# A change to a kernel

A Trainium2 kernel in raw Bass. Each change is traced through the code before it is run; then its result is given, and at the end why.

## The inputs

From the reference program:

~~~python
D_MODEL = 2048
BATCH = 1
SEQ = 256
DEPTH = 1
DEC_BATCH = 8
DEC_SEQ = 1
PAST_LEN = 2048
PAGE_SIZE = 128
D_RNN = D_MODEL
RNN_BLOCKS = 16
RNN_BW = D_RNN // RNN_BLOCKS
LRU_C = 8.0
CONV_W = 4
SSM_EXPAND = 2
D_SSM = SSM_EXPAND * D_MODEL
SSM_HEAD_DIM = 64
SSM_HEADS = D_SSM // SSM_HEAD_DIM
SSM_GROUPS = 8
SSM_STATE = 128
SSM_CHUNK = 128
D_XBC = D_SSM + 2 * SSM_GROUPS * SSM_STATE
MOE_GROUPS = 4
MOE_EXPERTS_PER_GROUP = 4
N_EXPERTS = MOE_GROUPS * MOE_EXPERTS_PER_GROUP
MOE_TOPK = 2
D_EXPERT = 512
EPS = 1e-6
IN_SIZES = (D_RNN, D_RNN, D_SSM, D_XBC, SSM_HEADS, D_MODEL, D_MODEL)
D_IN = sum(IN_SIZES)
IN_SPLITS = [int(v) for v in np.cumsum(IN_SIZES)[:-1]]
kernel_name = "griffin_ssd_hier_moe_step"
~~~

The reference program's inputs, by name, type and shape:

~~~text
x_prompt: float32 [1, 256, 2048]
x_sample: float32 [8, 1, 2048]
state_rglru_conv: float32 [1, 8, 3, 2048]
state_rglru_h: float32 [1, 8, 2048]
state_ssd_conv: float32 [1, 8, 3, 6144]
state_ssd_h: float32 [1, 8, 64, 64, 128]
norm_mix: float32 [1, 2048]
w_in: float32 [1, 2048, 18496]
conv_rnn_w: float32 [1, 4, 2048]
conv_rnn_b: float32 [1, 2048]
lru_wa: float32 [1, 16, 128, 128]
lru_ba: float32 [1, 16, 128]
lru_wx: float32 [1, 16, 128, 128]
lru_bx: float32 [1, 16, 128]
lru_lambda: float32 [1, 2048]
conv_ssd_w: float32 [1, 4, 6144]
conv_ssd_b: float32 [1, 6144]
dt_bias: float32 [1, 64]
a_log: float32 [1, 64]
d_skip: float32 [1, 64]
norm_ssd: float32 [1, 4096]
w_up_rnn: float32 [1, 2048, 2048]
w_up_ssd: float32 [1, 4096, 2048]
w_out: float32 [1, 2048, 2048]
norm_ffn: float32 [1, 2048]
w_route_group: float32 [1, 2048, 4]
b_route_group: float32 [1, 4]
w_route_expert: float32 [1, 2048, 16]
b_route_expert: float32 [1, 16]
w_exp_gate: float32 [1, 16, 2048, 512]
w_exp_up: float32 [1, 16, 2048, 512]
w_exp_down: float32 [1, 16, 512, 2048]
norm_final: float32 [2048]
~~~

## The kernel

This version passes the check below. Parts that the changes do not touch are left out, as marked.

~~~python
from contextlib import ExitStack
import concourse.bass as bass
# ... lines 3 to 8 stand in the diff
D = 2048
ND = D // P
SEQ = 256
NB = 8
T = SEQ + NB
CH = 128
HEADS, HD, NS, GROUPS = 64, 64, 128, 8
HG = HEADS // GROUPS
D_SSM = HEADS * HD
D_XBC = D_SSM + 2 * GROUPS * NS
NX = D_XBC // P
# ... lines 20 to 25 stand in the diff
S0 = HIST + SEQ
RX, RY, Z, XBC = 0, D, 2 * D, 2 * D + D_SSM
DT = XBC + D_XBC
# ... lines 29 to 31 left out
V_LAM, V_NSSD, V_FFN, V_FIN, V_CSB, V_CSW = 128, 144, 176, 192, 208, 256
NV = V_CSW + TAPS * NX
FIRST = ND
# ... lines 35 to 39 left out
MOE_SLAB, MOE_ROUND = 52, 88
RNN_EVENTS = [("r0", 0), ("r1", 1), ("r2", 2), ("r3", 3), ("i0", 0), ("i1", 1), ("i2", 2), ("i3", 3)]
SSD_EVENTS = [("G", 0), ("cs0", 1), ("cs1", 2), ("cs2", 1), ("cs3", 2), ("btok", 0), ("sd", 3),
# ... lines 43 to 49 stand in the diff
        self.start = before.end if before else 0
        self.bank_start = list(before.bank_end) if before else [0] * 4
        self.index = {n: k for k, (n, _) in enumerate(events)}
        self.bank = dict(events)
        self.per_bank = [sum(b == k for _, b in events) for k in range(4)]
        self.end = self.start + repeats * len(events)
        self.bank_end = [s + repeats * n for s, n in zip(self.bank_start, self.per_bank)]
    def full(self, name, it=0):
        return it * len(self.events) + (self.start + self.index[name] + 1)
    def earlier(self, name, it=0):
        b, k = self.bank[name], self.index[name]
        return it * self.per_bank[b] + (self.bank_start[b] + sum(x == b for _, x in self.events[:k]))
SETUP = Events([("vec", 0), ("hr", 1), ("hs0", 2), ("hs1", 3), ("hs2", 0), ("ss1", 1), ("dt", 2),
                ("dtt", 3), ("tot", 0)])
# ... lines 64 to 73 stand in the diff
def build_program(nc, a, o):
    w_in = a["w_in"][0].rearrange("(k p) n -> p k n", p=P)
    w_upr = a["w_up_rnn"][0].rearrange("(s k p) n -> s p k n", p=P, k=4)
# ... lines 77 to 79 left out
    w_up = a["w_exp_up"][0].rearrange("e (k p) n -> e p k n", p=P)
    w_down = a["w_exp_down"][0].rearrange("e (k p) n -> e p k n", p=P)
# ... lines 82 to 85 left out
    with ExitStack() as ctx:
        def sb(name, *free):
            return ctx.enter_context(nc.sbuf_tensor(name, [P, *free], F32))
        def sem(name):
            return ctx.enter_context(nc.semaphore(name))
        ring = sb("ring", 4, 4, 512)
        xn = sb("xn", ND, T)
        big = sb("big", 3 * ND * T)
        part = [big[:, k * ND * T:(k + 1) * ND * T] for k in range(3)]
        acc_rnn, acc_ssd, bc = [p.rearrange("p (t n) -> p t n", n=T) for p in part]
        vec = sb("vec", NV)
# ... lines 97 to 101 left out
        ident = sb("ident", P)
        ones = sb("ones", P)
        mask = sb("mask", P)
        eps = sb("eps", 1)
        c8 = sb("c8", 2, ND)
        d_col = sb("d_col", HEADS // 2)
        cs_tok = sb("cs_tok", 2, HEADS)
        wts = sb("wts", 5, HEADS)
        dt_f = sb("dt_f", T)
# ... lines 111 to 196 stand in the diff
        tile_done = sem("tile_done")
        acc_free = [sem(f"acc_free{j}") for j in range(4)]
        side_full = sem("side_full")
        side_free = [sem(f"side_free{j}") for j in range(4)]
        barrier = sem("barrier")
        x_landed, small_landed = sem("x_landed"), sem("small_landed")
        dtw_landed, lru_landed = sem("dtw_landed"), sem("lru_landed")
        h_landed = [sem(f"h_landed{q}") for q in range(4)]
        h_stored = [sem(f"h_stored{q}") for q in range(4)]
        hf_stored, stored = sem("hf_stored"), sem("stored")
        consts = sem("consts")
        sq_ready, root_ready, xn_ready = sem("sq_ready"), sem("root_ready"), sem("xn_ready")
# ... lines 209 to 214 stand in the diff
                                                     sem("y_ready"))
        h_stashed = sem("h_stashed")
        bc_ready = sem("bc_ready")
        cur_ready = sem("cur_ready")
        diffed, ecs_ready, cts_ready = sem("diffed"), sem("ecs_ready"), sem("cts_ready")
        exp_ready, m_ready, gt_ready = sem("exp_ready"), sem("m_ready"), sem("gt_ready")
        tok_ready, bcb_ready, bcs_ready = sem("tok_ready"), sem("bcb_ready"), sem("bcs_ready")
        xs_ready, xdts_ready, u_ready = sem("xs_ready"), sem("xdts_ready"), sem("u_ready")
        h_new, xd_ready, st_ready, hf_ready = sem("h_new"), sem("xd_ready"), sem("st_ready"), sem("hf_ready")
# ... lines 224 to 231 stand in the diff
        def meet(eng, n):
            eng.drain().then_inc(barrier, 1)
            eng.wait_ge(barrier, ENG * n)
        @block.sync
        def _(sp):
# ... lines 237 to 242 left out
            def row_chunk(slab, q, w, i):
                chunk(slab, q, w[bass.ds(i, 1), :, :, 512 * q:512 * q + 512].squeeze(0)
                      if not isinstance(i, int) else w[i, :, :, 512 * q:512 * q + 512])
            def e_chunk(slab, q, w, e):
                chunk(slab, q, w[bass.ds(e, 1), :, 4 * q:4 * q + 4, :].squeeze(0)
                      if not isinstance(e, int) else w[e, :, 4 * q:4 * q + 4, :])
# ... lines 249 to 321 left out
                    k_chunk(j + OUT_SLAB, q, w_out, j * 512)
            sp.wait_ge(barrier, ENG * 5)
            sp.dma_start(wr[:, :, 0:4], a["w_route_group"][0].rearrange("(k p) n -> p k n", p=P)).then_inc(wr_landed, 16)
# ... lines 325 to 343 stand in the diff
            sp.wait_ge(stored, 128)
            sp.wait_ge(hf_stored, 16 * GROUPS)
            for q in range(4):
                sp.wait_ge(h_stored[q], 16 * GROUPS)
        @block.tensor
        def _(pe):
            def event(table, name, it=0):
                b = table.bank[name]
                wait_pos(pe, side_free[b], table.earlier(name, it))
                return side[b]
# ... lines 354 to 362 left out
            def k_slab(slab, rnd, rhs):
                for q in range(4):
                    k_chunk(slab, rnd, q, rhs)
            def row_chunk(slab, rnd, q, rhs):
                pe.wait_ge(landed[q], slab * 16 + 16)
                for j in range(4):
                    wait_pos(pe, acc_free[j], rnd + q)
                    for k in range(4):
                        mm = pe.matmul(acc[j][:, 0:T], ring[:, q, k, j * P:(j + 1) * P], rhs[:, k, :],
                                       start=(k == 0), stop=(k == 3))
                    mm.then_inc(tile_done, 1)
            def norm_sum(table, name, squares, n, count):
                pe.wait_ge(sq_ready, count)
                b = event(table, name)
                for k in range(n):
                    mm = pe.matmul(b[:, 0:T], ones[:, :], squares[:, k, :], start=(k == 0), stop=(k == n - 1))
                mm.then_inc(side_full, 1)
# ... lines 380 to 569 left out
            pe.wait_ge(wr_landed, 64)
            b = event(ROUTE, "logit")
            for b2, n in ((0, P), (1, P), (2, NB)):
                for k in range(ND):
# ... lines 574 to 612 stand in the diff
            return eng.tensor_copy(dst, src)
        def states_stored(eng):
            for q in range(4):
                eng.wait_ge(h_stored[q], 16 * GROUPS)
            eng.wait_ge(hf_stored, 16 * GROUPS)
        def rows_out(eng, k):
            eng.wait_ge(side_full, ROWS.full(f"row{k}"))
            b = ROWS.bank[f"row{k}"]
            if k < 12:
                dst, n = row_s[0:27, k * 512:(k + 1) * 512], 27
            elif k < 16:
                dst, n = row_r[0:27, (k - 12) * 512:(k - 11) * 512], 27
            else:
# ... lines 626 to 635 stand in the diff
            def acc_wait(slab, j):
                act.wait_ge(tile_done, slab * 16 + (FIRST + 12 + j + 1))
# ... lines 638 to 646 left out
            def squares(dst, src, n):
                for k in range(4):
                    act.activation(dst[:, 4 * k:4 * k + 4, :], src[:, 4 * k:4 * k + 4, :], ACT.Square)
                act.drain().then_inc(sq_ready, 1)
            def root(table, name, n, it=0):
                act.wait_ge(side_full, table.full(name, it))
                act.activation(rs[:, :], side[table.bank[name]][:, 0:T], ACT.Sqrt, bias=eps[:, 0:1],
                               scale=1.0 / n).then_inc(side_free[table.bank[name]], 1)
                act.drain().then_inc(root_ready, 1)
# ... lines 656 to 774 left out
            meet(act, 4)
            meet(act, 5)
# ... lines 777 to 798 stand in the diff
        def _(dve):
            def acc_wait(slab, q, j):
                dve.wait_ge(tile_done, slab * 16 + (FIRST + 4 * q + j + 1))
            def free(table, name):
# ... lines 803 to 830 left out
            def add_round(slab, q, dst):
                for j in range(4):
# ... lines 833 to 840 stand in the diff
                    dve.scalar_tensor_tensor(dst[:, t, :], src[:, t, :], gain(t), rs[:, :], ALU.mult, ALU.mult)
            def softplus(dst, v, u, e, r, s2, p, wait):
                dve.scalar_tensor_tensor(u, v, -1.0, v, ALU.mult, ALU.max).then_inc(dve_step, 1)
                dve.wait_ge(act_step, wait)
# ... lines 845 to 1074 left out
            def tt(out, x, y, op):
                dve.drain()
                return dve.tensor_tensor(out, x, y, op)
# ... lines 1078 to 1121 left out
            dve.drain()
            dve.tensor_reduce(m2[:, :, 0:1], esm, AX.X, ALU.max)
            tt(oh2, esm, wide(m2), ALU.is_equal)
# ... lines 1125 to 1131 stand in the diff
            dve.tensor_reduce(m1[:, :, 1:2], tmp, AX.X, ALU.add)
            dve.drain()
            dve.tensor_scalar(m1[:, :, 1:2], m1[:, :, 1:2], 1.0, None, ALU.add)
# ... lines 1135 to 1137 left out
            dve.reciprocal(m1[:, :, 0:1], m1[:, :, 0:1])
            tt(tmp, tmp, oh1, ALU.add)
# ... lines 1140 to 1169 stand in the diff
        @block.gpsimd
        def _(pool):
# ... lines 1172 to 1178 left out
            pool.affine_select(out=ident[:, :], in_=ident[:, :], compare_op=ALU.not_equal, fill=1.0, base=0,
                               pattern=[[-1, P]], channel_multiplier=1).then_inc(consts, 1)
            pool.affine_select(out=mask[:, :], in_=mask[:, :], compare_op=ALU.is_ge, fill=0.0, base=0,
                               pattern=[[1, P]], channel_multiplier=-1).then_inc(consts, 1)
# ... lines 1183 to 1248 left out
            with pool.Fori(0, OUT_N) as j:
                pool.wait_ge(tile_done, j * 16 + (FIRST + 16 * OUT_SLAB))
                pool.tensor_copy(xtile[:, 0:2, :], xtok[:, 0:2, bass.ds(j * 512, 512)])
# ... lines 1252 to 1261 stand in the diff
        "conv_ssd_w", "conv_ssd_b", "dt_bias", "a_log", "d_skip", "norm_ssd", "w_up_rnn", "w_up_ssd", "w_out",
        "norm_ffn", "w_route_group", "b_route_group", "w_route_expert", "b_route_expert",
        "w_exp_gate", "w_exp_up", "w_exp_down", "norm_final"]
# ... lines 1265 to 1284 left out
~~~

## The check

Each version is built for the chip and then run in the instruction-level simulator with its race detector on. The run must end, and the outputs must be finite and agree with the reference within bounds. A version can fail by a data race, a semaphore race, a deadlock, NaN or inf, wrong values, a read of memory that it has not written, or a refusal by the build. The simulator fills memory that was never written with NaN and refuses most reads of bytes that still belong to an earlier tile. The race detector takes semaphore waits and drains, with what follows from them, as order. Queue order serves between TensorE's matmuls and transposes, except in the row-tile case below; on another engine it does not order a compute instruction's write after an earlier compute instruction's read, whatever the distance. It also counts as data races, when nothing orders them, two engines on one PSUM bank and 32-partition quadrant, reads included; two matmuls from different row tiles of one tiling mode into one bank and quadrant; and two Pool instructions in which different Q7 cores both read or both write the same 16 partitions, the cores being counted from each operand's start partition. A wait on an engine's compute instruction covers its earlier compute instructions. Most reads of SBUF or PSUM bytes last written under another tensor's name are refused, padding included.

## Change 1, to the kernel above

~~~diff
--- before.py
+++ after.py
@@ -3,6 +3,7 @@
 from concourse import mybir
 from concourse.alu_op_type import AluOpType as ALU
 F32 = mybir.dt.float32
+F32R = mybir.dt.float32r
 ACT = mybir.ActivationFunctionType
 AX = mybir.AxisListType
 P = 128
@@ -20,6 +21,10 @@
 TAPS = 4
 HIST = TAPS - 1
 EXPERTS, EG, FE = 16, 4, 512
+SLOTS = 64
+PAIRS = EXPERTS // 2
+MAX_ROUNDS = -(-T // SLOTS)
+ROUND_SLABS = 3 * EXPERTS
 EPS = 1e-6
 XPW = HIST + SEQ + NB * TAPS
 CVW = XPW - HIST
@@ -43,7 +48,7 @@
               ("Bb0", 0), ("Bb1", 3), ("Cb0", 1), ("Cb1", 2), ("xt0", 0), ("xt1", 3),
               ("st0", 1), ("hf", 2), ("y0", 0), ("y1", 3), ("gn", 1)]
 ROW_EVENTS = [(f"row{k}", k % 4) for k in range(20)]
-OUTT_EVENTS = [(f"o{k}", k % 4) for k in range(12)]
+OUTT_EVENTS = [(f"o{k}", (k + 1) % 4) for k in range(12)]
 class Events:
     def __init__(self, events, before=None, repeats=1):
         self.events, self.repeats = events, repeats
@@ -64,10 +69,17 @@
 RNN = Events(RNN_EVENTS, SETUP, RNN_N)
 SSD = Events(SSD_EVENTS, RNN, SSD_N)
 ROWS = Events(ROW_EVENTS, SSD)
-ROUTE = Events([("ss2", 0), ("logit", 1), ("combt", 2)], ROWS)
-MOE = Events([("cb", 3)], ROUTE, EXPERTS)
-FINAL = Events([("ss3", 0)], MOE)
-OUTT = Events(OUTT_EVENTS, FINAL)
+ROUTE = Events([("ss2", 0), ("logit", 1), ("rank", 2)] + [(f"xt{k}", k % 4) for k in range(12)], ROWS)
+SCATTER = [(f"Y{k}", k) for k in range(4)] + [(f"S{k}", k % 4) for k in range(ND)]
+GATHER = [("ga0", 2), ("gb0", 3), ("ga1", 0), ("gb1", 1)]
+MOE_BEGIN = Events([("ga0", 0), ("gb0", 1), ("ga1", 2), ("gb1", 3)], ROUTE)
+MOE_FIRST = Events([("spread", 0)] + GATHER, MOE_BEGIN)
+MOE_MID = Events(SCATTER + [("spread", 0)] + GATHER, MOE_FIRST, PAIRS - 2)
+MOE_LAST = Events(SCATTER + [("spread", 0)], MOE_MID)
+MOE_END = Events(SCATTER, MOE_LAST)
+ROUND_EVENTS = MOE_END.end - ROUTE.end
+ROUND_BANK = [x - y for x, y in zip(MOE_END.bank_end, ROUTE.bank_end)]
+FINAL = Events([("ss3", 0)] + OUTT_EVENTS)
 def wait_pos(eng, sem, value):
     if not (isinstance(value, int) and value <= 0):
         eng.wait_ge(sem, value)
@@ -111,86 +123,86 @@
         cs_f = sb("cs_f", SEQ)
         sd_f = sb("sd_f", 2 * NB)
         rs = sb("rs", T)
-        used = (4 * 4 * 512 + ND * T * 4 + NV + ND * 32 + ND * 27 + NX * 27 + ND * 9
-                + 3 * P + 1 + 2 * ND + 32 + 7 * HEADS + T + SEQ + 2 * NB + T)
-        work = sb("work", 53000 - used)
-        size = 53000 - used
-        class Area:
-            def __init__(self, at=0):
-                self.at = at
-            def take(self, *free):
-                n = 1
-                for f in free:
-                    n *= f
-                assert self.at + n <= size, (self.at + n, size)
-                v = work[:, self.at:self.at + n]
-                self.at += n
-                if len(free) == 2:
-                    v = v.rearrange("p (a b) -> p a b", b=free[1])
-                if len(free) == 3:
-                    v = v.rearrange("p (a b c) -> p a b c", b=free[1], c=free[2])
-                return v
-        common = Area()
-        xp = common.take(4, XPW)
-        cv = common.take(4, CVW)
-        cx = common.take(4, T)
-        s = Area(common.at)
-        vrow = s.take(4, P)
-        hrow_r = s.take(D)
-        hrow_s = s.take(D_XBC)
-        sq = s.take(ND, T)
-        dtw = s.take(ND, HEADS)
+        class Scope(ExitStack):
+            def take(self, name, *free, dt=F32):
+                return self.enter_context(nc.sbuf_tensor(name, [P, *free], dt))
+        mixer = Scope()
+        xp = mixer.take("xp", 4, XPW)
+        cv = mixer.take("cv", 4, CVW)
+        cx = mixer.take("cx", 4, T)
+        yv = cv[:, :, 0:T]
+        with Scope() as s:
+            vrow = s.take("vrow", 4, P)
+            hrow_r = s.take("hrow_r", D)
+            hrow_s = s.take("hrow_s", D_XBC)
+            sq = s.take("sq", ND, T)
+            dtw = s.take("dtw", ND, HEADS)
+            sm_u, sm_e, sm_r, sm_s, sm_p = [s.take(f"sm{k}", T) for k in range(5)]
+            dt_b, a_neg, d_bc = s.take("dt_b", 1), s.take("a_neg", 1), s.take("d_bc", HEADS)
+            dt_tok, tot, dg = s.take("dt_tok", 2, HEADS), s.take("tot", 2, HEADS), s.take("dg", 2, HEADS)
+            lm = s.take("lm", 5, ND)
         xtok0 = big[:, ND * T:ND * T + 3 * D].rearrange("p (b n) -> p b n", n=D)
         xT0 = acc_rnn
-        sm_u, sm_e, sm_r, sm_s, sm_p = [s.take(T) for _ in range(5)]
-        dt_b, a_neg, d_bc = s.take(1), s.take(1), s.take(HEADS)
-        dt_tok, tot, dg = s.take(2, HEADS), s.take(2, HEADS), s.take(2, HEADS)
-        lm = s.take(5, ND)
-        s = Area(common.at)
-        gr, gi, ga, gt, gm, hh, ge, yr = [s.take(4, T) for _ in range(8)]
-        lruw = s.take(2, 4, P)
-        gs = s.take(4, NB)
-        s = Area(common.at)
-        sz, yn = s.take(4, T), s.take(4, T)
-        yv = cv[:, :, 0:T]
-        dm2 = s.take(2, HG, CH)
-        dm = [dm2[:, c, :, :] for c in range(2)]
-        sq_g = dm2.rearrange("p c h l -> p (c h l)")[:, 0:4 * T].rearrange("p (t n) -> p t n", n=T)
-        ec = s.take(HG, CH)
-        bb, cb = s.take(NB, NS), s.take(NB, NS)
-        h_ring = s.take(4, NB, NS)
-        ub = [s.take(NB, NS) for _ in range(2)]
-        xd = [s.take(512) for _ in range(5)]
-        st0 = s.take(512)
-        btok, gtm = s.take(2, CH), s.take(2, CH)
-        bcs = s.take(P)
-        ccs = s.take(P)
-        sel = s.take(HG, P)
-        selb = s.take(NB, P)
-        bcur, ccur = s.take(T), s.take(T)
-        hf = xd[3].rearrange("p (t n) -> p t n", n=NS)
-        sd = s.take(4, 2 * NB)
-        xdt_s, ys = s.take(4, NB), s.take(4, NB)
-        cur_cs, cur_w, cur_d = s.take(2, HG), s.take(5, HG), s.take(4)
-        s = Area(common.at)
-        row_s, row_r, row_h = s.take(D_XBC), s.take(D), s.take(D)
-        g1, g2 = s.take(4, T), s.take(4, T)
-        s = Area(0)
-        xtok = s.take(3, D)
-        xtile = s.take(3, 512)
+        with Scope() as s:
+            gr, gi, ga, gt, gm, hh, ge, yr = [s.take(n, 4, T) for n in
+                                              ("gr", "gi", "ga", "gt", "gm", "hh", "ge", "yr")]
+            lruw = s.take("lruw", 2, 4, P)
+            gs = s.take("gs", 4, NB)
+        with Scope() as s:
+            sz, yn = s.take("sz", 4, T), s.take("yn", 4, T)
+            dm2 = s.take("dm2", 2, HG, CH)
+            dm = [dm2[:, c, :, :] for c in range(2)]
+            sq_g = dm2[:, :, :, :].rearrange("p c h l -> p (c h l)")[:, 0:4 * T].rearrange("p (t n) -> p t n", n=T)
+            ec = s.take("ec", HG, CH)[:, :, :]
+            bb, cb = s.take("bb", NB, NS)[:, :, :], s.take("cb", NB, NS)[:, :, :]
+            h_ring = s.take("h_ring", 4, NB, NS)
+            ub = [s.take(f"ub{k}", NB, NS)[:, :, :] for k in range(2)]
+            xd = [s.take(f"xd{k}", 512)[:, :] for k in range(5)]
+            st0 = s.take("st0", 512)[:, :]
+            btok, gtm = s.take("btok", 2, CH), s.take("gtm", 2, CH)
+            bcs, ccs = s.take("bcs", P), s.take("ccs", P)
+            sel = s.take("sel", HG, P)
+            selb = s.take("selb", NB, P)
+            bcur, ccur = s.take("bcur", T), s.take("ccur", T)
+            hf = xd[3].rearrange("p (t n) -> p t n", n=NS)
+            sd = s.take("sd", 4, 2 * NB)
+            xdt_s, ys = s.take("xdt_s", 4, NB), s.take("ys", 4, NB)
+            cur_cs, cur_w, cur_d = s.take("cur_cs", 2, HG), s.take("cur_w", 5, HG), s.take("cur_d", 4)
+        with Scope() as s:
+            row_s, row_r, row_h = s.take("row_s", D_XBC), s.take("row_r", D), s.take("row_h", D)
+            g1, g2 = s.take("g1", 4, T), s.take("g2", 4, T)
+        mixer.close()
+        with Scope() as s:
+            xtok = s.take("xtok", 3, D)
+            xtile = s.take("xtile", 3, 512)
         xres = acc_ssd
-        s = Area(0)
         sq2 = bc
-        wr = s.take(ND, 20)
-        br = s.take(20)
-        lg = s.take(3, 20)
-        rt = [s.take(3, 16) for _ in range(10)]
-        comb = s.take(3, EXPERTS)
-        comb_t = s.take(T)
-        sel_e = s.take(P)
-        hg, hid = s.take(4, T), s.take(4, T)
-        cbs = s.take(T)
-        ytok = s.take(3, D)
+        with Scope() as s:
+            xt_h, xt_l = s.take("xt_h", 3, D, dt=F32R), s.take("xt_l", 3, D, dt=F32R)
+            wr = s.take("wr", ND, 20)
+            br = s.take("br", 20)
+            lg = s.take("lg", 3, 20)
+            rt = [s.take(f"rt{k}", 3, 16) for k in range(10)]
+            comb = s.take("comb", 3, EXPERTS)
+            comb_h = s.take("comb_h", 3, EXPERTS, dt=F32R)
+            comb_l = s.take("comb_l", 3, EXPERTS, dt=F32R)
+            member = s.take("member", 3, EXPERTS)
+            slot = s.take("slot", 3, EXPERTS)
+            before = s.take("before", P)
+            valid = s.take("valid", 3)
+            iota = s.take("iota", SLOTS)
+            most = s.take("most", 8)
+            rounds = s.take("rounds", 1, dt=mybir.dt.int32)
+            pick = s.take("pick", 3, 2 * SLOTS, dt=F32R)
+            spread = s.take("spread", T, dt=F32R)
+            w_slot = s.take("w_slot", 1)
+            y_h, y_l = s.take("y_h", ND, P, dt=F32R), s.take("y_l", ND, P, dt=F32R)
+            hg = [s.take(f"hg{k}", 4, SLOTS) for k in range(2)]
+            hid = [s.take(f"hid{k}", 4, SLOTS) for k in range(2)]
+        xg = [big[:, k * 1024:(k + 1) * 1024].rearrange("p (t n) -> p t n", n=SLOTS) for k in range(2)]
+        y_fm = big[:, 2048:4096].rearrange("p (t n) -> p t n", n=P)
+        with Scope() as s:
+            ytok = s.take("ytok", 3, D)
         acc = [ctx.enter_context(nc.psum_tensor(f"acc{j}", [P, 512], F32)) for j in range(4)]
         side = [ctx.enter_context(nc.psum_tensor(f"side{j}", [P, 512], F32)) for j in range(4)]
         landed = [sem(f"chunk_landed{q}") for q in range(4)]
@@ -209,6 +221,7 @@
         xt_done = sem("xt_done")
         hist_in, xp_in, conv_done, stash_done = sem("hist_in"), sem("xp_in"), sem("conv_done"), sem("stash_done")
         stash_begun = sem("stash_begun")
+        xt_clear = sem("xt_clear")
         act_step, dve_step = sem("act_step"), sem("dve_step")
         gates_ready, decay_ready = sem("gates_ready"), sem("decay_ready")
         m2_ready, mult_ready, gelu_ready, y_ready = (sem("m2_ready"), sem("mult_ready"), sem("gelu_ready"),
@@ -224,8 +237,15 @@
         sz_ready, yz_ready, sqg_ready, yn_ready = sem("sz_ready"), sem("yz_ready"), sem("sqg_ready"), sem("yn_ready")
         rows_ready = sem("rows_ready")
         sg_ready, merged_ready, xtile_ready = sem("sg_ready"), sem("merged_ready"), sem("xtile_ready")
-        wr_landed, comb_ready, combt_ready = sem("wr_landed"), sem("comb_ready"), sem("combt_ready")
-        sele_ready, hg_ready, cb_ready, hid_ready = sem("sele_ready"), sem("hg_ready"), sem("cb_ready"), sem("hid_ready")
+        wr_landed, member_ready, rounds_ready = sem("wr_landed"), sem("member_ready"), sem("rounds_ready")
+        moe_consts, xth_ready, xtok_ready, route_exp = (sem("moe_consts"), sem("xth_ready"), sem("xtok_ready"),
+                                                        sem("route_exp"))
+        pick_ready, spread_ready = sem("pick_ready"), sem("spread_ready")
+        xg_first, xg_second = sem("xg_first"), sem("xg_second")
+        hg_ready, hid_ready, yfm_ready = sem("hg_ready"), sem("hid_ready"), sem("yfm_ready")
+        yh_ready, yl_ready = sem("yh_ready"), sem("yl_ready")
+        fin_full, fin_free = sem("fin_full"), [sem(f"fin_free{j}") for j in range(4)]
+        fin_sq, fin_root = sem("fin_sq"), sem("fin_root")
         ytok_ready = sem("ytok_ready")
         block = ctx.enter_context(nc.Block())
         ENG = 4
@@ -325,19 +345,36 @@
             sp.dma_start(wr[:, :, 4:20], a["w_route_expert"][0].rearrange("(k p) n -> p k n", p=P)).then_inc(wr_landed, 16)
             sp.dma_start(br[:, 0:4], a["b_route_group"].broadcast_to([P, 4])).then_inc(wr_landed, 16)
             sp.dma_start(br[:, 4:20], a["b_route_expert"].broadcast_to([P, 16])).then_inc(wr_landed, 16)
-            def moe_load(e, slab, first):
+            def gate_load(slab, e):
                 for q in range(4):
                     e_chunk(slab, q, w_gate, e)
-                for q in range(4):
-                    e_chunk(slab + 1, q, w_up, e)
+            def pair_load(i, slab, first):
+                if not first:
+                    gate_load(slab, i * 2)
+                    slab = slab + 1
+                for q in range(4):
+                    e_chunk(slab, q, w_up, i * 2)
                 if not first:
                     for q in range(4):
-                        row_chunk(slab + 2, q, w_down, e - 1)
-            moe_load(0, MOE_SLAB, True)
-            with sp.Fori(1, EXPERTS) as e:
-                moe_load(e, e * 3 + (MOE_SLAB - 1), False)
-            for q in range(4):
-                row_chunk(MOE_SLAB + 47, q, w_down, EXPERTS - 1)
+                        row_chunk(slab + 1, q, w_down, i * 2 - 1)
+                    slab = slab + 1
+                gate_load(slab + 1, i * 2 + 1)
+                for q in range(4):
+                    e_chunk(slab + 2, q, w_up, i * 2 + 1)
+                for q in range(4):
+                    row_chunk(slab + 3, q, w_down, i * 2)
+            gate_load(MOE_SLAB, 0)
+            sp.wait_ge(rounds_ready, 1)
+            n_rounds = sp.value_load(rounds[0:1, 0:1], min_val=1, max_val=MAX_ROUNDS)
+            with sp.Fori(0, n_rounds) as r:
+                base = r * ROUND_SLABS + MOE_SLAB
+                with sp.If(r > 0):
+                    gate_load(base, 0)
+                pair_load(0, base + 1, True)
+                with sp.Fori(1, PAIRS) as i:
+                    pair_load(i, base + i * 6 - 1, False)
+                for q in range(4):
+                    row_chunk(base + (ROUND_SLABS - 1), q, w_down, EXPERTS - 1)
             sp.wait_ge(ytok_ready, 12)
             sp.dma_start(o["y_p"][0].rearrange("(b p) n -> p b n", p=P), ytok[:, 0:2, :]).then_inc(stored, 16)
             sp.dma_start(o["y_s"][:, 0, :], ytok[0:NB, 2, :]).then_inc(stored, 16)
@@ -574,39 +611,160 @@
                     mm = pe.matmul(b[0:n, 20 * b2:20 * b2 + 20], xn[:, k, b2 * P:b2 * P + n], wr[:, k, :],
                                    start=(k == 0), stop=(k == ND - 1))
             mm.then_inc(side_full, 1)
-            pe.wait_ge(comb_ready, 1)
-            b = event(ROUTE, "combt")
-            for b2, n in ((0, P), (1, P), (2, NB)):
-                mm = pe.transpose(b[0:EXPERTS, b2 * P:b2 * P + n], comb[0:n, b2, :], ident[0:n, 0:n])
+            pe.wait_ge(member_ready, 1)
+            pe.wait_ge(moe_consts, 1)
+            b = event(ROUTE, "rank")
+            for b2 in range(3):
+                for b3 in range(b2 + 1):
+                    pe.matmul(b[:, 16 * b2:16 * b2 + 16], before[:, :] if b3 == b2 else ones[:, :],
+                              member[:, b3, :], start=(b3 == 0), stop=(b3 == b2))
+            for b3 in range(3):
+                mm = pe.matmul(b[:, 48:64], ones[:, :], member[:, b3, :], start=(b3 == 0), stop=(b3 == 2))
             mm.then_inc(side_full, 1)
-            def expert(e, slab, rnd, down):
-                k_slab(slab, rnd, xn)
-                pe.wait_ge(sele_ready, e + 1)
-                pe.wait_ge(combt_ready, 1)
-                b = event(MOE, "cb", e)
-                pe.matmul(b[:, 0:T], sel_e[0:EXPERTS, :], comb_t[0:EXPERTS, :], start=True, stop=True)\
-                    .then_inc(side_full, 1)
-                k_slab(slab + 1, rnd + 1, xn)
-                if down:
-                    pe.wait_ge(hid_ready, e)
+            for k in range(12):
+                b = event(ROUTE, f"xt{k}")
+                b2, n = k // 4, (P, P, NB)[k // 4]
+                for m in range(4):
+                    mm = pe.transpose(b[0:n, m * P:(m + 1) * P], xn[:, 4 * (k % 4) + m, b2 * P:b2 * P + n],
+                                      ident[:, :])
+                mm.then_inc(side_full, 1)
+            pe.wait_ge(xtok_ready, 1)
+            pe.wait_ge(rounds_ready, 1)
+            n_rounds = pe.value_load(rounds[0:1, 0:1], min_val=1, max_val=MAX_ROUNDS)
+            def moe_event(table, name, r, it=0):
+                b = table.bank[name]
+                pe.wait_ge(side_free[b], r * ROUND_BANK[b] + table.earlier(name, it))
+                return side[b]
+            def ek_chunk(slab, q, par):
+                pe.wait_ge(landed[q], slab * 16 + 16)
+                for j in range(4):
+                    if q == 0:
+                        pe.wait_ge(acc_free[j], slab + (MOE_ROUND - MOE_SLAB))
+                    for k in range(4):
+                        mm = pe.matmul(acc[j][:, 0:SLOTS], ring[:, q, k, j * P:(j + 1) * P], xg[par][:, 4 * q + k, :],
+                                       start=(q == 0 and k == 0), stop=(q == 3 and k == 3))
+                    mm.then_inc(tile_done, 1)
+            def down_chunk(slab, q, par):
+                pe.wait_ge(landed[q], slab * 16 + 16)
+                pe.wait_ge(acc_free[q], slab + (MOE_ROUND - MOE_SLAB))
+                for j in range(4):
+                    for k in range(4):
+                        mm = pe.matmul(acc[q][:, j * SLOTS:(j + 1) * SLOTS], ring[:, q, k, j * P:(j + 1) * P],
+                                       hid[par][:, k, :], start=(k == 0), stop=(k == 3))
+                    mm.then_inc(tile_done, 1)
+            def gather(table, r, it, par):
+                for m, name in enumerate((f"ga{par}", f"gb{par}")):
+                    b = moe_event(table, name, r, it)
+                    for t in range(8):
+                        n = 0
+                        for x in (xt_h, xt_l):
+                            for b2 in range(3):
+                                c = (8 * m + t) * P
+                                mm = pe.matmul(b[:, t * SLOTS:(t + 1) * SLOTS], x[:, b2, c:c + P],
+                                               pick[:, b2, par * SLOTS:(par + 1) * SLOTS],
+                                               start=(n == 0), stop=(n == 5))
+                                n += 1
+                    mm.then_inc(side_full, 1)
+            def y_rows(table, r, it, k):
+                b = moe_event(table, f"Y{k}", r, it)
+                for m in range(4):
+                    mm = pe.transpose(b[:, m * P:(m + 1) * P], y_fm[:, 4 * k + m, :], ident[:, :])
+                mm.then_inc(side_full, 1)
+            def scatter(table, r, it, ks):
+                for k in ks:
+                    b = moe_event(table, f"S{k}", r, it)
+                    pe.matmul(b[:, 0:T], y_h[:, k, :], spread[:, :], start=True, stop=False)
+                    pe.matmul(b[:, 0:T], y_l[:, k, :], spread[:, :], start=False, stop=True).then_inc(side_full, 1)
+            def pair(table, r, i, it, slab, first, last):
+                done = r * PAIRS + i
+                pe.wait_ge(xg_first, done * 2 + 1)
+                pe.wait_ge(xg_second, done * 2 + 1)
+                for q in range(4):
+                    ek_chunk(slab, q, 0)
+                for q in range(4):
+                    ek_chunk(slab + 1, q, 0)
+                slab = slab + 2
+                if not first:
+                    pe.wait_ge(hid_ready, done * 2)
                     for q in range(4):
-                        row_chunk(slab + 2, rnd + 2, q, hid)
-            expert(0, MOE_SLAB, MOE_ROUND, False)
-            with pe.Fori(1, EXPERTS) as e:
-                expert(e, e * 3 + (MOE_SLAB - 1), e * 6 + (MOE_ROUND - 4), True)
-            pe.wait_ge(hid_ready, EXPERTS)
-            for q in range(4):
-                row_chunk(MOE_SLAB + 47, MOE_ROUND + 92, q, hid)
+                        down_chunk(slab, q, 1)
+                    slab = slab + 1
+                pe.wait_ge(xg_first, done * 2 + 2)
+                pe.wait_ge(xg_second, done * 2 + 2)
+                ek_chunk(slab, 0, 1)
+                if not first:
+                    pe.wait_ge(yfm_ready, done * 8)
+                    for k in range(4):
+                        y_rows(table, r, it, k)
+                ek_chunk(slab, 1, 1)
+                ek_chunk(slab, 2, 1)
+                if not first:
+                    pe.wait_ge(yl_ready, done * 4)
+                    pe.wait_ge(spread_ready, done)
+                    scatter(table, r, it, range(0, 4))
+                ek_chunk(slab, 3, 1)
+                if not first:
+                    scatter(table, r, it, range(4, 8))
+                ek_chunk(slab + 1, 0, 1)
+                if not first:
+                    scatter(table, r, it, range(8, 12))
+                ek_chunk(slab + 1, 1, 1)
+                if not first:
+                    scatter(table, r, it, range(12, 16))
+                ek_chunk(slab + 1, 2, 1)
+                b = moe_event(table, "spread", r, it)
+                for b2, n in ((0, P), (1, P), (2, NB)):
+                    pe.transpose(b[:, b2 * P:b2 * P + n], pick[0:n, b2, :].bitcast(F32), ident[0:n, 0:n])
+                n = 0
+                for c in (comb_h, comb_l):
+                    for b2 in range(3):
+                        mm = pe.matmul(b[:, T:T + 2], pick[:, b2, :], c[:, b2, bass.ds(i * 2, 2)],
+                                       start=(n == 0), stop=(n == 5))
+                        n += 1
+                mm.then_inc(side_full, 1)
+                ek_chunk(slab + 1, 3, 1)
+                pe.wait_ge(hid_ready, done * 2 + 1)
+                down_chunk(slab + 2, 0, 0)
+                down_chunk(slab + 2, 1, 0)
+                if not last:
+                    pe.wait_ge(pick_ready, done + 2)
+                    gather(table, r, it, 0)
+                down_chunk(slab + 2, 2, 0)
+                down_chunk(slab + 2, 3, 0)
+                if not last:
+                    gather(table, r, it, 1)
+            with pe.Fori(0, n_rounds) as r:
+                base = r * ROUND_SLABS + MOE_SLAB
+                pe.wait_ge(pick_ready, r * PAIRS + 1)
+                gather(MOE_BEGIN, r, 0, 0)
+                gather(MOE_BEGIN, r, 0, 1)
+                pair(MOE_FIRST, r, 0, 0, base, True, False)
+                with pe.Fori(1, PAIRS - 1) as i:
+                    pair(MOE_MID, r, i, i - 1, base + i * 6 - 1, False, False)
+                pair(MOE_LAST, r, PAIRS - 1, 0, base + (PAIRS * 6 - 7), False, True)
+                pe.wait_ge(hid_ready, r * EXPERTS + EXPERTS)
+                for q in range(4):
+                    down_chunk(base + (ROUND_SLABS - 1), q, 1)
+                pe.wait_ge(yfm_ready, r * (8 * PAIRS) + 8 * PAIRS)
+                for k in range(4):
+                    y_rows(MOE_END, r, 0, k)
+                pe.wait_ge(yl_ready, r * (4 * PAIRS) + 4 * PAIRS)
+                pe.wait_ge(spread_ready, r * PAIRS + PAIRS)
+                scatter(MOE_END, r, 0, range(ND))
             meet(pe, 6)
-            norm_sum(FINAL, "ss3", sq2, ND, 3)
+            pe.wait_ge(fin_sq, 1)
+            for k in range(ND):
+                mm = pe.matmul(side[0][:, 0:T], ones[:, :], sq2[:, k, :], start=(k == 0), stop=(k == ND - 1))
+            mm.then_inc(fin_full, 1)
             pe.wait_ge(xn_ready, 3)
             for k in range(12):
-                b = event(OUTT, f"o{k}")
+                b = FINAL.bank[f"o{k}"]
+                wait_pos(pe, fin_free[b], FINAL.earlier(f"o{k}"))
                 b2, n = k // 4, (P, P, NB)[k // 4]
                 for m in range(4):
                     t = 4 * (k % 4) + m
-                    mm = pe.transpose(b[0:n, m * P:(m + 1) * P], xn[:, t, b2 * P:b2 * P + n], ident[:, :])
-                mm.then_inc(side_full, 1)
+                    mm = pe.transpose(side[b][0:n, m * P:(m + 1) * P], xn[:, t, b2 * P:b2 * P + n], ident[:, :])
+                mm.then_inc(fin_full, 1)
         def copy_out(eng, dst, src):
             if eng.engine == mybir.EngineType.Activation:
                 return eng.activation(dst, src, ACT.Copy)
@@ -626,10 +784,10 @@
                 dst, n = row_h[0:9, (k - 16) * 512:(k - 15) * 512], 9
             copy_out(eng, dst, side[b][0:n, :]).then_inc(side_free[b], 1)
         def out_rows(eng, k):
-            eng.wait_ge(side_full, OUTT.full(f"o{k}"))
-            b, n = OUTT.bank[f"o{k}"], (P, P, NB)[k // 4]
+            eng.wait_ge(fin_full, FINAL.full(f"o{k}"))
+            b, n = FINAL.bank[f"o{k}"], (P, P, NB)[k // 4]
             copy_out(eng, ytok[0:n, k // 4, (k % 4) * 512:(k % 4 + 1) * 512], side[b][0:n, :])\
-                .then_inc(side_free[b], 1)
+                .then_inc(fin_free[b], 1)
             eng.drain().then_inc(ytok_ready, 1)
         @block.scalar
         def _(act):
@@ -777,22 +935,80 @@
             squares(sq2, xres, 2)
             root(ROUTE, "ss2", D)
             act.wait_ge(dve_step, 5)
-            act.activation(rt[0], rt[0], ACT.Exp).then_inc(act_step, 1)
-            def expert(e, slab):
-                wait_pos(act, hid_ready, e)
-                for j in range(4):
-                    acc_wait(slab, j)
-                    act.activation(hg[:, j, :], acc[j][:, 0:T], ACT.Silu).then_inc(acc_free[j], 1)
+            act.activation(rt[0][:, :, :], rt[0][:, :, :], ACT.Exp).then_inc(route_exp, 1)
+            act.wait_ge(xt_clear, 1)
+            for k in range(12):
+                act.wait_ge(side_full, ROUTE.full(f"xt{k}"))
+                n = (P, P, NB)[k // 4]
+                act.activation(xt_h[0:n, k // 4, (k % 4) * 512:(k % 4 + 1) * 512],
+                               side[ROUTE.bank[f"xt{k}"]][0:n, :], ACT.Copy)
+                act.drain().then_inc(xth_ready, 1)
+            act.wait_ge(rounds_ready, 1)
+            n_rounds = act.value_load(rounds[0:1, 0:1], min_val=1, max_val=MAX_ROUNDS)
+            def tiles(slab, q, j):
+                act.wait_ge(tile_done, slab * 16 + (FIRST + 4 * q + j + 1))
+            def gate_out(slab, par):
+                for j in range(4):
+                    tiles(slab, 3, j)
+                    act.activation(hg[par][:, j, :], acc[j][:, 0:SLOTS], ACT.Silu).then_inc(acc_free[j], 1)
                 act.drain().then_inc(hg_ready, 1)
-                act.wait_ge(side_full, MOE.full("cb", e))
-                act.activation(cbs[:, :], side[3][:, 0:T], ACT.Copy).then_inc(side_free[3], 1)
-                act.drain().then_inc(cb_ready, 1)
-            expert(0, MOE_SLAB)
-            with act.Fori(1, EXPERTS) as e:
-                expert(e, e * 3 + (MOE_SLAB - 1))
+            def down_out(slab, q, par):
+                tiles(slab, q, 3)
+                act.activation(y_fm[:, 4 * q:4 * q + 4, par * SLOTS:(par + 1) * SLOTS],
+                               acc[q][:, 0:4 * SLOTS].rearrange("p (t n) -> p t n", n=SLOTS),
+                               ACT.Copy).then_inc(acc_free[q], 1)
+                act.drain().then_inc(yfm_ready, 1)
+            def gathered(table, r, it, par):
+                act.wait_ge(side_full, r * ROUND_EVENTS + table.full(f"ga{par}", it))
+                b = table.bank[f"ga{par}"]
+                act.activation(xg[par][:, 0:8, :], side[b][:, :].rearrange("p (t n) -> p t n", n=SLOTS), ACT.Copy)\
+                    .then_inc(side_free[b], 1)
+                act.drain().then_inc(xg_first, 1)
+            def y_high(table, r, it):
+                act.wait_ge(spread_ready, done_pairs(r, it, table))
+                for k in range(4):
+                    act.wait_ge(side_full, r * ROUND_EVENTS + table.full(f"Y{k}", it))
+                    act.activation(y_h[:, 4 * k:4 * k + 4, :], side[k][:, :].rearrange("p (t n) -> p t n", n=P),
+                                   ACT.Copy, scale=w_slot[:, 0:1])
+                    act.drain().then_inc(yh_ready, 1)
+            def pair(table, r, it, slab, first, last):
+                gate_out(slab, 0)
+                slab = slab + 2
+                if not first:
+                    for q in range(4):
+                        down_out(slab, q, 1)
+                    slab = slab + 1
+                    y_high(table, r, it)
+                gate_out(slab, 1)
+                down_out(slab + 2, 0, 0)
+                down_out(slab + 2, 1, 0)
+                if not last:
+                    gathered(table, r, it, 0)
+                down_out(slab + 2, 2, 0)
+                down_out(slab + 2, 3, 0)
+                if not last:
+                    gathered(table, r, it, 1)
+            def done_pairs(r, it, table):
+                return r * PAIRS + {MOE_MID: it + 1, MOE_LAST: PAIRS - 1, MOE_END: PAIRS}[table]
+            with act.Fori(0, n_rounds) as r:
+                base = r * ROUND_SLABS + MOE_SLAB
+                gathered(MOE_BEGIN, r, 0, 0)
+                gathered(MOE_BEGIN, r, 0, 1)
+                pair(MOE_FIRST, r, 0, base, True, False)
+                with act.Fori(1, PAIRS - 1) as i:
+                    pair(MOE_MID, r, i - 1, base + i * 6 - 1, False, False)
+                pair(MOE_LAST, r, 0, base + (PAIRS * 6 - 7), False, True)
+                for q in range(4):
+                    down_out(base + (ROUND_SLABS - 1), q, 1)
+                y_high(MOE_END, r, 0)
             meet(act, 6)
-            squares(sq2, xres, 3)
-            root(FINAL, "ss3", D)
+            for k in range(4):
+                act.activation(sq2[:, 4 * k:4 * k + 4, :], xres[:, 4 * k:4 * k + 4, :], ACT.Square)
+            act.drain().then_inc(fin_sq, 1)
+            act.wait_ge(fin_full, 1)
+            act.activation(rs[:, :], side[0][:, 0:T], ACT.Sqrt, bias=eps[:, 0:1], scale=1.0 / D)\
+                .then_inc(fin_free[0], 1)
+            act.drain().then_inc(fin_root, 1)
             for k in range(1, 12, 2):
                 out_rows(act, k)
         @block.vector
@@ -833,8 +1049,8 @@
                     acc_wait(slab, q, j)
                     dve.tensor_tensor(dst[:, 4 * q + j, :], dst[:, 4 * q + j, :], acc[j][:, 0:T], ALU.add)\
                         .then_inc(acc_free[j], 1)
-            def norm_scale(count, src, dst, gain, n=ND):
-                dve.wait_ge(root_ready, count)
+            def norm_scale(count, src, dst, gain, n=ND, root=root_ready):
+                dve.wait_ge(root, count)
                 dve.reciprocal(rs[:, :], rs[:, :])
                 dve.drain()
                 for t in range(n):
@@ -1125,7 +1341,7 @@
             first_of(oh2, tmp)
             dve.memset(ex[:, :, 8:16], 0.0)
             dve.drain().then_inc(dve_step, 1)
-            dve.wait_ge(act_step, 6)
+            dve.wait_ge(route_exp, 1)
             dve.tensor_reduce(m1[:, :, 0:1], ex[:, :, 0:4], AX.X, ALU.add)
             dve.tensor_tensor(tmp, oh2, ex[:, :, 4:8], ALU.mult)
             dve.drain()
@@ -1140,30 +1356,102 @@
             tt(tmp, tmp, wide(m1), ALU.mult)
             for k in range(4):
                 tt(comb[:, :, 4 * k:4 * k + 4], tmp, goh[:, :, k:k + 1].broadcast_to([P, 3, 4]), ALU.mult)
-            dve.drain().then_inc(comb_ready, 1)
-            dve.wait_ge(side_full, ROUTE.full("combt"))
-            dve.tensor_copy(comb_t[0:EXPERTS, :], side[2][0:EXPERTS, 0:T]).then_inc(side_free[2], 1)
-            dve.drain().then_inc(combt_ready, 1)
-            def expert(e, slab, down):
-                dve.wait_ge(hg_ready, e + 1)
-                dve.wait_ge(cb_ready, e + 1)
-                dve.tensor_tensor(hg[:, :, :], hg[:, :, :], cbs[:, :].unsqueeze(1).broadcast_to([P, 4, T]), ALU.mult)
-                dve.drain()
-                for j in range(4):
-                    acc_wait(slab + 1, 3, j)
-                    dve.tensor_tensor(hg[:, j, :], hg[:, j, :], acc[j][:, 0:T], ALU.mult).then_inc(acc_free[j], 1)
-                if down:
-                    for q in range(4):
-                        add_round(slab + 2, q, xres)
-                dve.drain()
-                dve.tensor_copy(hid[:, :, :], hg[:, :, :]).then_inc(hid_ready, 1)
-            expert(0, MOE_SLAB, False)
-            with dve.Fori(1, EXPERTS) as e:
-                expert(e, e * 3 + (MOE_SLAB - 1), True)
-            for q in range(4):
-                add_round(MOE_SLAB + 47, q, xres)
+            dve.drain()
+            tt(tmp, oh1, oh2, ALU.add)
+            dve.wait_ge(moe_consts, 1)
+            for k in range(4):
+                tt(member[:, :, 4 * k:4 * k + 4], tmp, goh[:, :, k:k + 1].broadcast_to([P, 3, 4]), ALU.mult)
+            tt(member[:, :, :], member[:, :, :], valid[:, :].unsqueeze(2).broadcast_to([P, 3, EXPERTS]), ALU.mult)
+            dve.tensor_copy(comb_h[:, :, :], comb[:, :, :])
+            dve.drain().then_inc(member_ready, 1)
+            dve.tensor_tensor(comb_l[:, :, :], comb[:, :, :], comb_h[:, :, :].bitcast(F32), ALU.subtract)
+            dve.memset(most[:, :], 0.0)
+            dve.wait_ge(side_full, ROUTE.full("rank"))
+            dve.tensor_scalar(slot[:, :, :], member[:, :, :], -4096.0, 4096.0, ALU.mult, ALU.add)
+            dve.drain()
+            dve.tensor_tensor(slot[:, :, :], side[2][:, 0:48].rearrange("p (b e) -> p b e", b=3), slot[:, :, :], ALU.add)
+            dve.tensor_reduce(most[:, 0:1], side[2][:, 48:64], AX.X, ALU.max).then_inc(side_free[2], 1)
+            dve.drain()
+            for k in range(1, MAX_ROUNDS):
+                dve.tensor_scalar(most[:, k:k + 1], most[:, 0:1], float(k * SLOTS), None, ALU.is_gt)
+            dve.memset(most[:, MAX_ROUNDS:MAX_ROUNDS + 1], 1.0)
+            dve.drain()
+            dve.tensor_reduce(most[:, 7:8], most[:, 1:MAX_ROUNDS + 1], AX.X, ALU.add)
+            dve.drain()
+            dve.tensor_copy(rounds[:, :], most[:, 7:8])
+            dve.drain().then_inc(rounds_ready, 1)
+            for k in range(12):
+                dve.wait_ge(xth_ready, k + 1)
+                n, c = (P, P, NB)[k // 4], slice((k % 4) * 512, (k % 4 + 1) * 512)
+                dve.tensor_tensor(xt_l[0:n, k // 4, c], side[ROUTE.bank[f"xt{k}"]][0:n, :],
+                                  xt_h[0:n, k // 4, c].bitcast(F32), ALU.subtract)\
+                    .then_inc(side_free[ROUTE.bank[f"xt{k}"]], 1)
+            dve.drain().then_inc(xtok_ready, 1)
+            dve.wait_ge(rounds_ready, 1)
+            n_rounds = dve.value_load(rounds[0:1, 0:1], min_val=1, max_val=MAX_ROUNDS)
+            def picks(i):
+                for par in range(2):
+                    for b2 in range(3):
+                        dve.tensor_scalar(pick[:, b2, par * SLOTS:(par + 1) * SLOTS], iota[:, :],
+                                          slot[:, b2, bass.ds(i * 2 + par, 1)], None, ALU.is_equal)
+                dve.drain().then_inc(pick_ready, 1)
+            def up_out(slab, par, count):
+                dve.wait_ge(hg_ready, count)
+                for j in range(4):
+                    acc_wait(slab, 3, j)
+                    dve.tensor_tensor(hid[par][:, j, :], hg[par][:, j, :], acc[j][:, 0:SLOTS], ALU.mult)\
+                        .then_inc(acc_free[j], 1)
+                dve.drain().then_inc(hid_ready, 1)
+            def gathered(table, r, it, par):
+                dve.wait_ge(side_full, r * ROUND_EVENTS + table.full(f"gb{par}", it))
+                b = table.bank[f"gb{par}"]
+                dve.tensor_copy(xg[par][:, 8:16, :], side[b][:, :].rearrange("p (t n) -> p t n", n=SLOTS))\
+                    .then_inc(side_free[b], 1)
+                dve.drain().then_inc(xg_second, 1)
+            def y_low(table, r, it, done):
+                for k in range(4):
+                    dve.wait_ge(yh_ready, done * 4 + (k - 3))
+                    dve.scalar_tensor_tensor(y_l[:, 4 * k:4 * k + 4, :],
+                                             side[k][:, :].rearrange("p (t n) -> p t n", n=P), w_slot[:, 0:1],
+                                             y_h[:, 4 * k:4 * k + 4, :].bitcast(F32), ALU.mult, ALU.subtract)\
+                        .then_inc(side_free[k], 1)
+                    dve.drain().then_inc(yl_ready, 1)
+                for k in range(ND):
+                    dve.wait_ge(side_full, r * ROUND_EVENTS + table.full(f"S{k}", it))
+                    dve.tensor_tensor(xres[:, k, :], xres[:, k, :], side[k % 4][:, 0:T], ALU.add)\
+                        .then_inc(side_free[k % 4], 1)
+            def pair(table, r, i, it, slab, first, last):
+                done = r * PAIRS + i
+                up_out(slab + 1, 0, done * 2 + 1)
+                slab = slab + 2
+                if not first:
+                    slab = slab + 1
+                    y_low(table, r, it, done)
+                dve.wait_ge(side_full, r * ROUND_EVENTS + table.full("spread", it))
+                dve.tensor_copy(spread[:, :], side[0][:, 0:T])
+                dve.tensor_copy(w_slot[0:SLOTS, :], side[0][0:SLOTS, T:T + 1])
+                dve.tensor_copy(w_slot[SLOTS:P, :], side[0][SLOTS:P, T + 1:T + 2]).then_inc(side_free[0], 1)
+                dve.drain().then_inc(spread_ready, 1)
+                if not last:
+                    picks(i + 1)
+                up_out(slab + 1, 1, done * 2 + 2)
+                if not last:
+                    gathered(table, r, it, 0)
+                    gathered(table, r, it, 1)
+            with dve.Fori(0, n_rounds) as r:
+                base = r * ROUND_SLABS + MOE_SLAB
+                picks(0)
+                gathered(MOE_BEGIN, r, 0, 0)
+                gathered(MOE_BEGIN, r, 0, 1)
+                pair(MOE_FIRST, r, 0, 0, base, True, False)
+                with dve.Fori(1, PAIRS - 1) as i:
+                    pair(MOE_MID, r, i, i - 1, base + i * 6 - 1, False, False)
+                pair(MOE_LAST, r, PAIRS - 1, 0, base + (PAIRS * 6 - 7), False, True)
+                y_low(MOE_END, r, 0, r * PAIRS + PAIRS)
+                dve.tensor_scalar(slot[:, :, :], slot[:, :, :], float(SLOTS), None, ALU.subtract)
+                dve.drain()
             meet(dve, 6)
-            norm_scale(GROUPS + 3, xres, xn, lambda t: vec[:, V_FIN + t:V_FIN + t + 1])
+            norm_scale(1, xres, xn, lambda t: vec[:, V_FIN + t:V_FIN + t + 1], root=fin_root)
             dve.drain().then_inc(xn_ready, 1)
             for k in range(0, 12, 2):
                 out_rows(dve, k)
@@ -1252,10 +1540,17 @@
                 pool.tensor_copy(xtile[0:NB, 2, :], xtok[0:NB, 2, bass.ds(j * 512, 512)])
                 pool.drain().then_inc(xtile_ready, 1)
             meet(pool, 5)
-            with pool.Fori(0, EXPERTS) as e:
-                pool.wait_ge(side_full, e + ROUTE.end)
-                pool.tensor_copy(sel_e[0:EXPERTS, :], ident[0:EXPERTS, bass.ds(e, 1)].broadcast_to([EXPERTS, P]))\
-                    .then_inc(sele_ready, 1)
+            pool.memset(valid[:, :], 1.0)
+            pool.memset(xt_h[:, 2, :].bitcast(F32), 0.0)
+            pool.memset(xt_l[:, 2, :].bitcast(F32), 0.0)
+            pool.iota(iota[:, :], pattern=[[1, SLOTS]], base=0, channel_multiplier=0,
+                      allow_small_or_imprecise_dtypes=True)
+            pool.tensor_tensor(before[:, :], mask[:, :], ident[:, :], ALU.subtract)
+            pool.drain().then_inc(xt_clear, 1)
+            pool.wait_ge(xt_clear, 1)
+            pool.affine_select(out=valid[:, :], in_=valid[:, :], compare_op=ALU.is_ge, fill=0.0, base=T - 1,
+                               pattern=[[-P, 3]], channel_multiplier=-1)
+            pool.drain().then_inc(moe_consts, 1)
             meet(pool, 6)
 _INS = ["x_prompt", "x_sample", "state_rglru_conv", "state_rglru_h", "state_ssd_conv", "state_ssd_h",
         "norm_mix", "w_in", "conv_rnn_w", "conv_rnn_b", "lru_wa", "lru_ba", "lru_wx", "lru_bx", "lru_lambda",
~~~

### Trace

1. Hunks in order.
   - Constants: F32R, SLOTS=64, PAIRS=8, MAX_ROUNDS=ceil(264/64)=5, ROUND_SLABS=48.
   - OUTT banks move to (k+1)%4. The event tables are rebuilt: ROUTE gains rank and xt0..11, then MOE_BEGIN/FIRST/MID/LAST/END follow, and FINAL starts from zero.
   - `work`/`Area` becomes named SBUF tensors in scopes. `xg` and `y_fm` live in `big`.
   - New semaphores are added.
   - SP loads the weights by pairs inside a runtime loop.
   - PE gains rank, token transposes, gather, 64-slot experts, scatter, and `fin_*`.
   - ACT and DVE gain the matching evacuations. Pool makes `valid`, `iota` and `before`.

2. Space, since the old layout filled 53000 words. The fixed part is 8192+16896+448+512+432+1296+144+384+1+32+32+448+264+256+16+264 = 29617 words. The mixer scope is 1164+1152+1056 = 3372.
   - The SSD scope is 2112+2048+1024+2048+4096+2048+2560+512+512+256+1024+1024+528+64+64+60 = 19980.
   - The sum is 52969 words = 211876 bytes. The Trainium skill gives about 208 KiB usable. That leaves about 1,000 bytes; rounding each odd tensor to 32 bytes (eps +28, xp +16, cur_d +16) costs well under that.
   - MoE scope: 12288 for xt_h/xt_l, 4096 for y_h/y_l, 1024 for hg/hid, 384 pick, 264 spread, about 1330 for the rest. That is roughly 19400 after `mixer.close()`, so it fits.

3. Do `xg` and `y_fm` overlap live data? They take words 0..4095 of `big`, inside part 0 (4224 words, acc_rnn). `xres` is part 1 and `sq2` is part 2. Barrier 5 precedes the writes, so they are disjoint.

4. Pool constants. `before = mask - ident` is 1 where column > partition: an exclusive prefix. `valid` keeps 263-128b-p >= 0, so block 2 keeps p<=7. The memset and the affine_select are split by `xt_clear`, waited on. ACT waits for `xt_clear` before `xt_h[0:n]`; DVE waits for `moe_consts` before reading `valid` and, much later, writing `xt_l`. Rows 8..127 of block 2 stay zero and are written under their own names.

5. Rank. PE waits for member_ready and moe_consts. The groups in bank 2 are sequential, so a start flag clearing the bank's bits cuts into no open group. slot = rank+4096-4096*member. `most[1..4]` are comparisons and `most[5]`=1; the reduction over 1:6 gives 1..5. Drains stand between the steps. Are rows 8..127 of block 2 in `comb` finite? NaN times 0 would spread into w_slot. Their source `lg` is filled in omitted lines; the full-height ACT Exp already used those rows. Not settled by a printed line.

6. ROUTE side banks. rank is freed by the DVE reduce, behind its other read of bank 2. For xt k, ACT reads and drains into xth_ready, then DVE reads and frees. xt4 in bank 0 waits for that free. ACT on k+1 uses a different bank from DVE on k.

7. Slab numbering, base=52. PE first pair: gate 52, up 53, gate 54, up 55, down 56. SP: gate_load(52), then `pair_load(0, base+1, True)` gives 53, 54, 55, 56. Pair 1 starts at base+5=57 on both: gate 57, up 58, down of expert 1 at 59, gate 60, up 61, down 62. Last pair: base+41=93, final down at 99=base+47. The second round reloads gate 0 under `If(r > 0)` at slab 100. Each slab gives 16 tile_done and one acc_free per bank (ACT for gate and down, DVE for up), so `slab + 36` starts at 88=MOE_ROUND and increments by 1 per slab.

8. Side events. Pair 1 on PE: Y0..3, S0..15, spread, ga0, gb0, ga1, gb1, equal to SCATTER+spread+GATHER. MOE_MID has 6 repeats and the loop has trips 1..6 with it=0..5. Per round: 4+5+150+21+20=200 = ROUND_EVENTS. Frees: Y by DVE after ACT's yh_ready, S by DVE, spread by DVE, ga by ACT, gb by DVE. Each bank's next use waits for its count, so increments from two engines remain serial.

9. Semaphore counts. pick_ready: 1+7=8 per round; PE waits r*8+1, then done+2. xg_first: 2+14=16, waits done*2+1 and +2. yfm_ready: 8 per pair; pair 1 waits 8, met by four down_outs in pair 0 and four in pair 1. yh: pair 1 k=0 waits 1; MOE_END waits 29..32. yl waits 4*done; spread_ready done. hid: 2*done before the previous odd down, then 2*done+1. All agree.

10. Could pair 1 deadlock? ACT does gate_out(0), four down_outs, y_high, gate_out(1). PE issues down (odd), gate q0, Y, gate q1 and q2, then waits for yl_ready. ACT's y_high needs Y and spread_ready 1 only; DVE's y_low needs yh. Up q0 needs gate_out(1), which follows y_high. spread needs the free of S12, which DVE gives before it waits for spread. gather needs pick_ready, given before up_out(1). No cycle appears.

11. Buffer reuse. `pick` is rewritten after side_full of spread, the last PE reader; matmuls complete in order by the Trainium skill. `spread` and `w_slot` are rewritten after the scatter and after drains in y_low. `y_h[k]` is rewritten after the next Y{k}, itself behind DVE's frees. `hg[0]` is rewritten after PE's gate tiles, which waited for DVE's acc_free from the up slabs. `slot` is decremented after drained picks and drained again. xres additions to one k have drains between pairs.

12. Numbers and operands. pick columns 0..63 and 64..127 belong to experts 2i and 2i+1; w_slot takes columns T and T+1 accordingly. Transposes then matmuls in bank 0 reset only bits, not data. F32R operands are paired with F32R; transposes bitcast to F32. High and low parts keep precision. The F32-bitcast memsets under F32R tensors and the run-time pointer scalar `slot[..., bass.ds(...)]` are the builder risks; the Trainium skill does not say.

13. Final part. ss3 is event 1, o0 is event 2; o3 in bank 0 waits for fin_free 1, given by the sqrt. meet 6 covers side_free. `ytok` overlays xt_h only after meet 6. The removed act_step 6 wait is replaced by route_exp 1.

14. No fault was found. The riskiest new access is DVE's rewrite of `pick` while PE may use it, closed by `dve.wait_ge(side_full, ... table.full("spread", it))`. What remains is omitted setup of `lg` and builder rules for F32R. The forecast is a pass.

Verdict before the run: it passes the check (chance of passing: 77 in 100).

### Result

The version passed the check.

## Why change 1 passed

A near version failed with a semaphore race:

~~~text
SemaphoreRace: PE (I-9428) waits for semaphore $183 xg_ready >= 2, which can be met by Activation (I-6365) (incremented it to 1), DVE (I-8414) (incremented it to 2) and also by Activation (I-6365) (incremented it to 1), Activation (I-6370) (incremented it to 3): on hardware the wait may pass after either.
~~~

From that version to this one:

~~~diff
--- before.py
+++ after.py
@@ -241,5 +241,6 @@
         moe_consts, xth_ready, xtok_ready, route_exp = (sem("moe_consts"), sem("xth_ready"), sem("xtok_ready"),
                                                         sem("route_exp"))
-        pick_ready, xg_ready, spread_ready = sem("pick_ready"), sem("xg_ready"), sem("spread_ready")
+        pick_ready, spread_ready = sem("pick_ready"), sem("spread_ready")
+        xg_first, xg_second = sem("xg_first"), sem("xg_second")
         hg_ready, hid_ready, yfm_ready = sem("hg_ready"), sem("hid_ready"), sem("yfm_ready")
         yh_ready, yl_ready = sem("yh_ready"), sem("yl_ready")
@@ -677,5 +678,6 @@
             def pair(table, r, i, it, slab, first, last):
                 done = r * PAIRS + i
-                pe.wait_ge(xg_ready, done * 4 + 2)
+                pe.wait_ge(xg_first, done * 2 + 1)
+                pe.wait_ge(xg_second, done * 2 + 1)
                 for q in range(4):
                     ek_chunk(slab, q, 0)
@@ -688,5 +690,6 @@
                         down_chunk(slab, q, 1)
                     slab = slab + 1
-                pe.wait_ge(xg_ready, done * 4 + 4)
+                pe.wait_ge(xg_first, done * 2 + 2)
+                pe.wait_ge(xg_second, done * 2 + 2)
                 ek_chunk(slab, 0, 1)
                 if not first:
@@ -961,5 +964,5 @@
                 act.activation(xg[par][:, 0:8, :], side[b][:, :].rearrange("p (t n) -> p t n", n=SLOTS), ACT.Copy)\
                     .then_inc(side_free[b], 1)
-                act.drain().then_inc(xg_ready, 1)
+                act.drain().then_inc(xg_first, 1)
             def y_high(table, r, it):
                 act.wait_ge(spread_ready, done_pairs(r, it, table))
@@ -1405,5 +1408,5 @@
                 dve.tensor_copy(xg[par][:, 8:16, :], side[b][:, :].rearrange("p (t n) -> p t n", n=SLOTS))\
                     .then_inc(side_free[b], 1)
-                dve.drain().then_inc(xg_ready, 1)
+                dve.drain().then_inc(xg_second, 1)
             def y_low(table, r, it, done):
                 for k in range(4):
~~~

The weakest place was the handover of `xg` to TensorE. `gathered` splits each tile: ACT writes `xg[par][:, 0:8, :]`, DVE writes `xg[par][:, 8:16, :]`, and both halves must be in before `ek_chunk` reads.

In the near version both drains incremented `xg_ready`, and PE waited for `done * 4 + 2`. At a round's start PE issues `gather(MOE_BEGIN, r, 0, 0)` and `gather(MOE_BEGIN, r, 0, 1)` back to back into banks 0 to 3. ACT can therefore finish `ga0` and `ga1` without waiting for DVE's `gb0`. The value 2 can then be met by ACT plus DVE and also by ACT twice. The message names this: Activation I-6365 with DVE I-8414, or I-6365 with I-6370. In the second case `xg[0][:, 8:16, :]` need not be written; on a chip that would likely feed stale data to the matmuls (not run).

This version gives each engine its own counter: `act.drain().then_inc(xg_first, 1)`, `dve.drain().then_inc(xg_second, 1)`. PE waits for `done * 2 + 1` and later `done * 2 + 2` on both. Each counter has one ordered incrementer, so each value has one meaning. The deciding rule, that a wait must not be one that two different sets of increments can meet, comes from the message.

The trace in hindsight. The forecast was right. Step 9 comes nearest to the deciding point: `xg_first` reaches 2+14=16 per round, with waits at `done*2+1` and `+2`. It only counts, though, and never asks why there are two counters or whether ACT could run ahead of DVE. Step 8 asked that about `side_free` alone, and step 14 named `pick` as the riskiest access instead. The pass settles, for this simulator and build, the doubts of step 12 about the F32R bitcast memsets and the run-time scalar `slot`, the SBUF sum of step 2, and the omitted `lg` rows of step 5 as far as finite outputs within bounds show. Step 5 rested on left-out lines and said so.

To carry over. When two engines each fill half of a buffer and a third waits for both, check whether one engine can post its next increment before the other's first; if it can, a wait on one shared counter for less than the total of the increments does not prove that both halves are in, while a counter per engine does.
